# A change to a kernel

A Trainium2 kernel in raw Bass. Each change is traced through the code before it is run; then its result is given, and at the end why.

## The inputs

From the reference program:

~~~python
D_MODEL = 1024
BATCH = 1
SEQ = 2048
DEPTH = 1
DEC_BATCH = 8
DEC_SEQ = 4
PAST_LEN = 2048
PAGE_SIZE = 128
CHUNK = 128
A_GROUPS = 4
A_WIDTH = D_MODEL // 2
A_GROUP_DIM = A_WIDTH // A_GROUPS
HEAD_DIM = 64
B_HEADS = (D_MODEL // 2) // HEAD_DIM
B_KV_HEADS = 2
B_GROUP = B_HEADS // B_KV_HEADS
WINDOW = 128
ROPE_THETA = 10000.0
N_BRANCH = 2
N_GROUPS = 4
EXPERTS_PER_GROUP = 8
N_EXPERTS = N_GROUPS * EXPERTS_PER_GROUP
TOP_K = 2
EXPERT_HIDDEN = D_MODEL // 4
MOE_BLOCK = 128
EPS = 1e-6
Q_WIDTH = B_HEADS * HEAD_DIM
KV_WIDTH = B_KV_HEADS * HEAD_DIM
PROJ_SPLITS = [A_WIDTH, 2 * A_WIDTH, 2 * A_WIDTH + Q_WIDTH, 2 * A_WIDTH + Q_WIDTH + KV_WIDTH, 2 * A_WIDTH + Q_WIDTH + 2 * KV_WIDTH]
PROJ_COLS = 2 * A_WIDTH + Q_WIDTH + 2 * KV_WIDTH + N_BRANCH * D_MODEL
kernel_name = "gated_parallel_chunkmlp_swa_hmoe_step"
_drawn_inputs = setup_inputs
def setup_inputs(seed: int = 0) -> dict:
    key = jax.random.key(seed)
    ks = jax.random.split(key, 32)
    f32 = jnp.float32
    def nrm(k, shape, scale=1.0):
        return jax.random.normal(k, shape, f32) * scale
    L = DEPTH
    D = D_MODEL
    cw = min(WINDOW, PAST_LEN)
    return {
        'x_prompt': nrm(ks[0], (BATCH, SEQ, D)),
        'x_sample': nrm(ks[1], (DEC_BATCH, DEC_SEQ, D)),
        'cache_k': nrm(ks[2], (L, DEC_BATCH, cw, B_KV_HEADS, HEAD_DIM)),
        'cache_v': nrm(ks[3], (L, DEC_BATCH, cw, B_KV_HEADS, HEAD_DIM)),
        'c_prompt': nrm(ks[4], (BATCH, D)),
        'c_sample': nrm(ks[5], (DEC_BATCH, D)),
        'w_ada': nrm(ks[6], (L, D, 6 * D), 0.5 * D ** -0.5),
        'b_ada': nrm(ks[7], (L, 6 * D), 0.02),
        'norm1_g': 1.0 + nrm(ks[8], (L, D), 0.02),
        'w_in': nrm(ks[9], (L, D, PROJ_COLS), D ** -0.5),
        'ln_v_g': 1.0 + nrm(ks[10], (L, A_WIDTH), 0.02),
        'ln_v_b': nrm(ks[11], (L, A_WIDTH), 0.02),
        'w_s': nrm(ks[12], (L, A_GROUPS, CHUNK, CHUNK), CHUNK ** -0.5),
        'b_s': 1.0 + nrm(ks[13], (L, A_GROUPS, CHUNK), 0.02),
        'attn_sinks': nrm(ks[14], (L, B_HEADS), 0.5),
        'w_pa': nrm(ks[15], (L, A_WIDTH, D), A_WIDTH ** -0.5),
        'w_pb': nrm(ks[16], (L, Q_WIDTH, D), Q_WIDTH ** -0.5),
        'w_o': nrm(ks[17], (L, D, D), D ** -0.5),
        'norm2_g': 1.0 + nrm(ks[18], (L, D), 0.02),
        'w_rg': nrm(ks[19], (L, D, N_GROUPS), D ** -0.5),
        'b_rg': nrm(ks[20], (L, N_GROUPS), 0.01),
        'w_re': nrm(ks[21], (L, D, N_EXPERTS), D ** -0.5),
        'b_re': nrm(ks[22], (L, N_EXPERTS), 0.01),
        'w_gate': nrm(ks[23], (L, N_EXPERTS, D, EXPERT_HIDDEN), D ** -0.5),
        'w_up': nrm(ks[24], (L, N_EXPERTS, D, EXPERT_HIDDEN), D ** -0.5),
        'w_down': nrm(ks[25], (L, N_EXPERTS, EXPERT_HIDDEN, D), EXPERT_HIDDEN ** -0.5),
        'normf_g': 1.0 + nrm(ks[26], (D,), 0.02),
    }
def setup_inputs(seed=0):
    import zlib
    import numpy as np
    out = dict(_drawn_inputs(seed))
    spreads = {}
    factors = {'cache_k': 2.884,
     'norm1_g': 2.69,
     'ln_v_g': 2.686,
     'ln_v_b': 2.755,
     'b_s': 8.0,
     'attn_sinks': 63.882,
     'norm2_g': 5.338,
     'b_rg': 8.0,
     'b_re': 8.0,
     'normf_g': 7.669}
    for name, (base, spread) in spreads.items():
        noise = np.random.default_rng([zlib.crc32(name.encode()), seed]).standard_normal(out[name].shape)
        drawn = base * np.exp(spread * noise) if base else spread * noise
        out[name] = __import__('jax').numpy.asarray(drawn.astype(out[name].dtype))
    for name, factor in factors.items():
        out[name] = (out[name] * factor).astype(out[name].dtype)
    return out
~~~

## The kernel

This version passes the check below. Parts that the changes do not touch are left out, as marked.

~~~python
from contextlib import ExitStack
import numpy as np
import concourse.bass as bass
from concourse import mybir
F32 = mybir.dt.float32
F32R = mybir.dt.float32r
I32 = mybir.dt.int32
U32 = mybir.dt.uint32
ALU = mybir.AluOpType
ACT = mybir.ActivationFunctionType
AX_X = mybir.AxisListType.X
P = 128
D = 1024
KD = D // P
SEQ = 2048
PAST = 2048
DEC_B, DEC_T = 8, 4
MS = DEC_B * DEC_T
NT = SEQ // P
TOKENS = SEQ + MS
AW = 512
GROUPS_A = 4
HD = 64
NH = 8
NKV = 2
NC = NH // NKV
WIN = 128
N_GROUPS, PER_GROUP = 4, 8
NE = N_GROUPS * PER_GROUP
# ... lines 30 to 32 left out
MIX_COLS = 2 * AW + NH * HD + 2 * NKV * HD
GATE_A, GATE_B = MIX_COLS, MIX_COLS + D
# ... lines 35 to 50 left out
def constants():
# ... lines 52 to 67 left out
    small = np.zeros((P, 48), np.float32)
# ... lines 69 to 75 left out
def program(nc, a, outs):
    stack = ExitStack()
    with stack:
        def dram(name, shape, dt=F32):
            return nc.dram_tensor(name, shape, dt).ap()
# ... lines 81 to 91 left out
        kept = {
            "counts": stack.enter_context(nc.sbuf_tensor("expert_counts", [P, NE], F32)),
# ... lines 94 to 99 stand in the diff
    def sb(name, shape, dt=F32):
        return ctx.enter_context(nc.sbuf_tensor(name, shape, dt))
    used = []
    def clear():
        nc.clear_and_free_semaphores(used)
        nc.all_engine_barrier()
    ctx.callback(clear)
    def sem(name):
        used.append(nc.alloc_semaphore(name))
        return used[-1]
    return sb, sem
# ... lines 111 to 113 left out
def banks(nc, ctx, name):
    return [ctx.enter_context(nc.psum_tensor(f"{name}{n}", [P, 512], F32)) for n in range(8)]
def three(pe, out, left, right, first=True, last=True):
# ... lines 117 to 120 left out
def sweep_mixers(nc, a, s, kept, outs):
    k_prompt, v_prompt, k_sample, v_sample, chunk_v = outs[2:]
# ... lines 123 to 128 stand in the diff
        with nc.sbuf_tensor("w_ada_slices", [P, KD - 1, 2 * D], F32) as w_ada:
            pass
# ... lines 131 to 140 stand in the diff
        t1 = sb("rope_cos_part", [P, AW])
        t2 = sb("rope_sin_part", [P, AW])
        qr = sb("q_rotated", [P, NC, NKV, HD])
        kr = sb("k_rotated", [P, NKV * HD])
        qT = sb("qT", [P, NC, P])
        kT = sb("kT_prev_cur", [P, 2, P])
# ... lines 147 to 153 stand in the diff
        rope = sb("rope_rows", [P, 2 * HD])
        mask = sb("masks", [P, 2, 2 * P])
        mask_s = sb("mask_sample", [P, P + DEC_T])
# ... lines 157 to 163 left out
        sink_s = sb("sink_sample", [P, NKV])
# ... lines 165 to 171 stand in the diff
        mean_sq, var_eps, half_ready = sem("mean_sq"), sem("var_eps"), sem("half_ready")
# ... lines 173 to 175 left out
        q_done, kv_done, v_done, u_done = sem("q_proj"), sem("kv_proj"), sem("v_proj"), sem("u_proj")
# ... lines 177 to 182 left out
        weighed, pv_done, obT_hi, obT_lo = sem("probs_weighed"), sem("pv"), sem("obT_hi"), sem("obT_lo")
        mixed, oa_ready, oa_turned, oaT_hi, oaT_lo = (sem("mixed"), sem("out_a"), sem("oa_turned"), sem("oaT_hi"), sem("oaT_lo"))
# ... lines 185 to 191 stand in the diff
        c_tanhed, c_silued, c_turned, c_ready = sem("c_tanhed"), sem("c_silued"), sem("c_turned"), sem("c_t_ready")
        ada_summed, ada_rows, ada_stored, spread, mod_ready = sem("ada_summed"), sem("ada_rows"), sem("ada_stored"), sem("mod_spread"), sem("mod_ready")
        w_hi_ready, w_lo_ready = sem("w_hi_ready"), sem("w_lo_ready")
        block = ctx.enter_context(nc.Block())
        S = NT
        R = 1 + DEC_B
# ... lines 198 to 202 left out
        slices = [w_ada[:, k, :] for k in range(KD - 1)] + [sc[:, :, :].rearrange("p h k -> p (h k)")]
# ... lines 204 to 208 left out
        HQ = NKV * NC * DEC_T
# ... lines 210 to 216 left out
        def _(sp):
# ... lines 218 to 224 left out
            for j in range(4):
                rows = slice(32 * j, 32 * j + R)
# ... lines 227 to 242 left out
            def sample_constants():
# ... lines 244 to 252 left out
                with nc.allow_non_contiguous_dma(reason="a few small transposed vectors, once"):
# ... lines 254 to 257 left out
                    for b in range(4):
                        for g in range(NKV):
                            at = b * HQ + g * NC * DEC_T
                            for j in range(2):
                                sp.dma_start(sink_s[at:at + NC * DEC_T, j:j + 1],
                                             by_head[g * NC:(g + 1) * NC, :].unsqueeze(1).to_broadcast([NC, DEC_T, 1])).then_inc(sample_in, 16)
            def stores(i, m):
                sp.wait_ge(lo_ready, i + 1)
                sp.wait_ge(hi_ready, i + 1)
                for n in range(2):
                    dst = s["hT"][bass.ds(i, 1), :, n * D:(n + 1) * D] if not isinstance(i, int) else s["hT"][i:i + 1, :, n * D:(n + 1) * D]
                    sp.dma_start(dst.rearrange("o p (k m) -> p (o k) m", m=P)[:, :, 0:m], hT[n][:, :, 0:m].bitcast(F32)).then_inc(stored_h, 16)
            def rows_b(i):
# ... lines 271 to 284 stand in the diff
            def angles(i, m):
# ... lines 286 to 288 left out
            stores(0, P)
            sample_constants()
# ... lines 291 to 303 stand in the diff
            sp.dma_start(x[0:MS, :], a["x_sample"].rearrange("b t d -> (b t) d")).then_inc(x_in, 16)
# ... lines 305 to 319 stand in the diff
            sp.dma_start(k_sample[0].rearrange("b t g d -> (b t) (g d)"), kr[0:MS, :]).then_inc(stored_kv, 16)
            sp.dma_start(v_sample[0].rearrange("b t g d -> (b t) (g d)"), vv[0:MS, 2, :]).then_inc(stored_kv, 16)
            sp.wait_ge(stored_kv, 64)
            sp.wait_ge(pv_done, NT)
# ... lines 324 to 337 stand in the diff
            pool.memset(ada[:, :], 0.0).then_inc(zeroed, 1)
            pool.memset(gains[:, :], 0.0).then_inc(zeroed, 1)
            pool.memset(t1[:, :], 0.0).then_inc(zeroed, 1)
            pool.memset(half[:, :], -0.5).then_inc(half_ready, 1)
# ... lines 342 to 377 left out
        def _(act):
# ... lines 379 to 417 left out
            def turned(i, m, first):
                act.wait_ge(qk_turned, i + 1)
                nc.scalar.copy(qT[:, :, 0:m], ps[0][:, :].rearrange("p (k m) -> p k m", m=P)[:, :, 0:m]).then_inc(qT_ready, 1)
                if not first:
                    act.wait_ge(k_moved, i)
                nc.scalar.copy(kT[:, 1, 0:m], ps[1][:, 0:m]).then_inc(kT_ready, 1)
            def gelu_u(i, m, first):
                act.wait_ge(u_done, i + 1)
# ... lines 426 to 437 stand in the diff
                    last = nc.scalar.activation(sc[:, h, :], sc[:, h, :], ACT.Exp, scale=HD ** -0.5,
                                                bias=tiny[:, 16 + h:17 + h], accum_out=tiny[:, 32 + h:33 + h])
                last = nc.scalar.activation(tiny[:, 40:48], tiny[:, 24:32], ACT.Exp).then_inc(probs, 1)
            def tile(i, first=False, m_next=P):
# ... lines 442 to 446 left out
                if first:
                    act.wait_ge(ws_turned, 1)
                    nc.scalar.copy(wsT[:, :, :], ps[6][:, :].rearrange("p (g i) -> p g i", i=P)).then_inc(wsT_ready, 1)
                    nc.scalar.copy(wsT_s[:, :, :], ps[7][0:MS, 0:4 * MS].rearrange("p (g i) -> p g i", i=MS)).then_inc(wsT_ready, 1)
                else:
                    back_out(i - 1)
# ... lines 453 to 459 stand in the diff
                act.wait_ge(raw_in[k], 16)
                nc.scalar.copy(w_hi[:, k, :], w_raw[:, k, :]).then_inc(w_hi_ready, 1)
# ... lines 462 to 482 left out
            square(S, MS)
            tile(NT - 1, m_next=MS)
            act.wait_ge(stored_kv, 32)
            values(S, MS, False)
            gelu_v(S, MS)
            back_probs(NT - 1)
# ... lines 489 to 503 stand in the diff
                dve.wait_ge(rrms, i + 1)
# ... lines 505 to 508 left out
            def low(i, m):
                dve.wait_ge(hi_ready, i + 1)
                for n in range(2):
                    last = nc.vector.tensor_tensor(hT[1][:, 4 * n:4 * n + 4, 0:m],
                                                   ps[n][:, :].rearrange("p (k m) -> p k m", m=P)[:, :, 0:m],
                                                   hT[0][:, 4 * n:4 * n + 4, 0:m].bitcast(F32), ALU.subtract)
                last.then_inc(lo_ready, 1)
# ... lines 516 to 554 left out
            def out_a(i, m, b):
                if isinstance(i, int) and i == 0:
                    dve.wait_ge(ada_stored, 64)
                dve.wait_ge(mixed, i + 1)
                dve.wait_ge(u_gelu, i + 1)
                for g in range(GROUPS_A):
                    at = slice(g * P, (g + 1) * P)
# ... lines 562 to 572 stand in the diff
                heads = slice(4 * half, 4 * half + 4)
                at = lambda base: tiny[:, base + 4 * half:base + 4 * half + 4]
                if half == 0:
                    dve.wait_ge(scored, i + 1)
                for n in (2 * half, 2 * half + 1):
# ... lines 578 to 608 left out
            def tile(i, mask_i, first=False, m_next=P, g_next=mod):
# ... lines 610 to 616 left out
                    low_b(i - 1)
# ... lines 618 to 624 stand in the diff
                nc.vector.tensor_tensor(w_lo[:, k, :], w_raw[:, k, :], w_hi[:, k, :].bitcast(F32), ALU.subtract).then_inc(w_lo_ready, 1)
# ... lines 626 to 661 left out
            dve.wait_ge(sample_in, 16 * (3 + GROUPS_A + 4 * NKV * 2))
            tile(NT - 1, mask[:, 1, :], m_next=MS, g_next=mod_s)
            c = queries(S, MS)
            sums(NT - 1)
            dve.wait_ge(stored_kv, 32)
            keys(S, MS, c)
            dve.wait_ge(qk_rot, S + 1)
# ... lines 669 to 674 stand in the diff
                half = slice(g * HD, (g + 1) * HD)
                own = q_apart[half, :, g * NC * DEC_T:(g + 1) * NC * DEC_T].rearrange("p b (c t) -> p c b t", c=NC)
                nc.vector.tensor_copy(own, qT[half, :, 0:MS].rearrange("p c (b t) -> p c b t", b=DEC_B)).then_inc(smp_dve, 1)
            for n in range(2):
# ... lines 679 to 685 stand in the diff
            dve.wait_ge(smp_dve, 7)
            nc.vector.tensor_reduce(tiny[:, 8:10], s_rows, AX_X, ALU.max).then_inc(smp_dve, 1)
            dve.wait_ge(smp_dve, 8)
            nc.vector.scalar_tensor_tensor(out=tiny[:, 8:10], in0=tiny[:, 8:10], scalar=HD ** -0.5, in1=sink_s[:, :],
                                           op0=ALU.mult, op1=ALU.max).then_inc(smp_dve, 1)
            dve.wait_ge(smp_dve, 9)
            nc.vector.tensor_scalar(tiny[:, 16:18], tiny[:, 8:10], -1.0, None, ALU.mult).then_inc(smp_dve, 1)
# ... lines 693 to 695 left out
            nc.vector.tensor_tensor(tiny[:, 32:34], tiny[:, 32:34], tiny[:, 40:42], ALU.add).then_inc(smp_dve, 1)
            dve.wait_ge(smp_dve, 11)
            nc.vector.reciprocal(tiny[:, 48:50], tiny[:, 32:34]).then_inc(smp_dve, 1)
            dve.wait_ge(smp_dve, 12)
            nc.vector.tensor_tensor(s_rows, s_rows, tiny[:, 48:50].unsqueeze(2).to_broadcast([P, 2, P + DEC_T]), ALU.mult).then_inc(smp_dve, 1)
            dve.wait_ge(smp_scored, 2)
            nc.vector.tensor_copy(pT_s, ps[4][:, 0:256]).then_inc(smp_dve, 1)
# ... lines 703 to 714 stand in the diff
            def turn(out, src, m=P):
                return nc.tensor.transpose(out, src, ident[0:m, 0:m])
# ... lines 717 to 829 left out
            for j in (2, 3, 0, 1):
                rows = slice(32 * j, 32 * j + 32)
# ... lines 832 to 852 left out
            for b in range(DEC_B):
                rows = slice(b % 4 * HQ, (b % 4 + 1) * HQ)
# ... lines 855 to 870 left out
            last.then_inc(smp_scored, 1)
def view(t, m, n):
    return t.rearrange("p (k m) -> p k m", m=P)[:, 0:n, 0:m]
def gate_a(nc, a, s, kept, sem, ps, weights, shared):
    with ExitStack() as ctx:
        sb = lambda name, shape, dt=F32: ctx.enter_context(nc.sbuf_tensor(name, shape, dt))
        w, raw, raw_in, raw_hi, raw_lo, raw_used, sample_T, quarter = weights
# ... lines 878 to 884 stand in the diff
        wc = [sb(f"w_ada_part{n}", [P, 4, 512]) for n in range(2)]
# ... lines 886 to 888 left out
# ... lines 889 to 896 stand in the diff
        wc_in, c_ready, ada_done = (sem("ga_wc_in0"), sem("ga_wc_in1")), sem("ga_c_now"), sem("ga_ada")
        bias_in, ada_rows, ada_scaled, ada_stored = sem("ga_bias_in"), sem("ga_ada_rows"), sem("ga_ada_scaled"), sem("ga_ada_stored")
# ... lines 899 to 947 stand in the diff
            for j, part in enumerate(PARTS):
# ... lines 949 to 982 left out
# ... lines 983 to 989 stand in the diff
# ... lines 990 to 992 left out
            nc.scalar.copy(pb[:, 0, 0:Q], ps[6][:, 0:Q]).then_inc(pb_ready, 1)
# ... lines 994 to 1012 left out
        def on_vector(dve):
            def low(ks):
                for k in ks:
# ... lines 1016 to 1030 stand in the diff
                                           op0=ALU.add, op1=ALU.mult).then_inc(ma_ready, 1)
            low(range(KD + 4, KW))
            def condition(i, k, half, before):
                if before is not None:
                    wait_apart(dve, ada_done, before, passed)
                nc.vector.tensor_copy(c_now[half][:, :], kept["c_t"][:, bass.ds(k, 1), :].rearrange("p o r -> p (o r)")).then_inc(c_ready, 1)
# ... lines 1037 to 1054 left out
            for half in range(2):
                dve.wait_ge(ada_done, NT - 1 + half)
                at = slice(half * 512, (half + 1) * 512)
                for j in range(4):
                    rows = slice(32 * j, 32 * j + R)
                    nc.vector.tensor_tensor(sums[rows, at], ps[6 + half][rows, :], sums[rows, at], ALU.add).then_inc(ada_rows, 1)
            dve.wait_ge(ada_rows, 8)
            rows = slice(32 * PARTS.index(SCALE2), 32 * PARTS.index(SCALE2) + R)
# ... lines 1063 to 1065 left out
        def on_tensor(pe):
# ... lines 1067 to 1080 left out
            def tile(i, par, landed):
                h, oa, ob_ = lefts(par)
                pe.wait_ge(tile_in[par], landed)
# ... lines 1084 to 1086 left out
                product(2, oa, KD, 4).then_inc(pa_done, 1)
# ... lines 1088 to 1096 stand in the diff
                                            start=(k == first), stop=(k == last), tile_position=(0, j * MS))
                    if j == 2 and k == last:
                        done.then_inc((gated, pa_done, pb_done)[(KD - 1, KD + 3, KW - 1).index(k)], 1)
                done.then_inc(raw_used, 1)
            def first_tiles():
# ... lines 1102 to 1104 left out
                for k in range(KW):
# ... lines 1106 to 1108 left out
                    if k < KD:
                        done = slice_of(0, h, 0, k, KD)
                    elif k < KD + 4:
                        if k == KD:
                            pe.wait_ge(tile_in[1], 32)
                        done = slice_of(2, oa, KD, k - KD, 4)
                    else:
                        if k == KD + 4:
                            pe.wait_ge(tanhed, 1)
                        done = slice_of(4, ob_, KD + 4, k - KD - 4, 4)
                    if k in (KD - 1, KD + 3, KW - 1):
                        done.then_inc((gated, pa_done, pb_done)[(KD - 1, KD + 3, KW - 1).index(k)], 1)
            def condition(i, half, landed, first=False, last=False):
                pe.wait_ge(wc_in[half], landed)
                pe.wait_ge(c_ready, i + 1)
                for j in range(4):
                    done = nc.tensor.matmul(ps[6 + half][32 * j:32 * j + R, :], c_now[half][:, :], wc[half][:, j, :],
# ... lines 1126 to 1141 left out
def gate_b(nc, a, s, kept, sem, ps, weights, shared, small, ready, early):
    with ExitStack() as ctx:
        sb = lambda name, shape, dt=F32: ctx.enter_context(nc.sbuf_tensor(name, shape, dt))
# ... lines 1145 to 1151 stand in the diff
        mT = [sb(f"merged_T_{n}", [P, D], F32R) for n in ("hi", "lo")]
# ... lines 1153 to 1161 left out
        before = sb("before", [P, P])
        ones = sb("ones", [P, P])
        half = kept["half"]
# ... lines 1165 to 1195 left out
        sample_in, quartered, rows_added, rows_copied = [sem(f"gb_{n}") for n in ("sample_in", "quarters", "rows_added", "rows_copied")]
# ... lines 1197 to 1205 stand in the diff
                if k == 0:
# ... lines 1207 to 1210 left out
                    sp.wait_ge(shared["pb_done"], NT + 1)
# ... lines 1212 to 1218 stand in the diff
                src = s["hT"][bass.ds(i - 1, 1), :, :].rearrange("o p c -> p (o c)")
                sp.dma_start(hb[:, :].bitcast(F32), src).then_inc(h_in, 16)
# ... lines 1221 to 1229 left out
            def stores(i, m=P):
                at = lambda rows: rows[bass.ds((i - 1) * P, P), :] if m == P else rows[NT * P:NT * P + MS, :].rearrange("r (j c) -> j r c", j=4)
                sp.wait_ge(x1_ready, i + 1)
                sp.dma_start(at(s["x1"]), x[:, 0:wide(m)]).then_inc(stored_x1, 16)
                sp.wait_ge(h2_ready, i + 1)
                sp.dma_start(at(s["h2"]), h2[:, 0:wide(m)]).then_inc(stored_h2, 16)
# ... lines 1236 to 1374 left out
            def low(ks):
                for k in ks:
                    dve.wait_ge(raw_hi, KW + k + 1)
                    dve.wait_ge(raw_used, KW + k + 1)
                    nc.vector.tensor_tensor(w(1, k), raw(k), w(0, k).bitcast(F32), ALU.subtract).then_inc(raw_lo, 1)
# ... lines 1380 to 1517 left out
        def on_tensor(pe):
# ... lines 1519 to 1525 left out
            def product(bank, lhs, k0, first=False):
                for k in range(KD):
                    if first:
                        pe.wait_ge(raw_lo, KW + k0 + k + 1)
# ... lines 1530 to 1536 stand in the diff
                    if j == 2 and k == KD - 1:
                        last.then_inc(done, 1)
                last.then_inc(raw_used, 1)
            h_left = lambda h, k: hb[:, (h * KD + k) * P:(h * KD + k + 1) * P]
            def first_gates():
                sample(2, sample_T[:, 0, :], 0, 0, gated)
# ... lines 1543 to 1549 left out
            def gate(i, m):
# ... lines 1551 to 1624 left out
GU = KD * 2 * EH
DOWN = 2 * D
def load_gate_up(sp, a, ring, e, slot, done):
    ww = ring[:, slot * GU:(slot + 1) * GU].rearrange("p (k c) -> p k c", k=KD)
    one = lambda t: t[0, bass.ds(e, 1), :, :].rearrange("o (k p) h -> p (o k) h", p=P)
    sp.dma_start(ww[:, :, 0:EH], one(a["w_gate"])).then_inc(done, 16)
    sp.dma_start(ww[:, :, EH:], one(a["w_up"])).then_inc(done, 16)
# ... lines 1632 to 1638 stand in the diff
    ends = sb("block_ends_f", [P, NE])
    ends_i = sb("block_ends_i", [P, NE], I32)
    m = sb("ended", [P, 2, NE])
# ... lines 1642 to 1647 stand in the diff
        def step(instruction):
# ... lines 1649 to 1651 left out
        number = small[:, 40:41]
        step(nc.vector.memset(zero[:, :], 0.0))
        dve.wait_ge(ready["counted"], NT + 1)
# ... lines 1655 to 1674 left out
        nc.vector.tensor_scalar(lists[:, 0:P], lists[:, 0:P], RING - 1, None, ALU.bitwise_and).then_inc(ready["lists"], 1)
# ... lines 1676 to 1681 left out
def late_rows(ring, spare):
    slot = lambda n: ring[:, n * GU:(n + 1) * GU].rearrange("p (k d) -> p k d", d=D)
    gates = [slot(1)[:, k, :] for k in range(3)]
    rows = [slot(n)[:, k, :] for n in (0, 2, 3) for k in range(4)] + [spare[:, k, :] for k in range(NT + 1 - 12)]
    return (lambda at, m: rows[at][0:m, :]), gates
def experts(nc, a, s, kept, sb, sem, ps, ring, downs, listing, ready, outs):
    lists, ends, rest_cell = listing
    HG = GU // 2
    xg = sb("gathered", [P, 2, D])
    xT = [[sb(f"gathered_T{n}_{part}", [P, KD, P], F32R) for part in ("hi", "lo")] for n in range(2)]
# ... lines 1692 to 1695 left out
    hT = [sb(f"hidden_T{n}", [P, 2, P]) for n in range(2)]
# ... lines 1697 to 1699 left out
    w_in, d_in = ready["w_in"], ready["d_in"]
# ... lines 1701 to 1708 left out
    NB, NX, NS = 4, 8, 12
    g_in, out_stored, late_in = [sem(f"c_pairs_in{k}") for k in range(NB)], sem("c_stored"), [sem(f"c_x1_in{k}") for k in range(2)]
    paired, weighted, summed = sem("c_paired"), sem("c_weighted"), sem("c_summed")
    sumsq, mean, root, done = sem("c_sumsq"), sem("c_mean"), sem("c_root"), sem("c_done")
    xc, (gate, gate_s, gf) = late_rows(ring, ready["spare_rows"])
    sq = ring[:, GU + 3 * D:GU + 4 * D]
# ... lines 1715 to 1717 left out
        src = s["y2"][i * 2 * P:i * 2 * P + 2 * m, :].rearrange("(t k) d -> t k d", k=2)
# ... lines 1719 to 1724 left out
    LAST = 4
    TOTAL, REST = 3, 4
    half = lambda slot: 1 if slot == LAST else slot % 2
# ... lines 1728 to 1759 left out
        def expert(g, slot, first=False):
# ... lines 1761 to 1779 left out
        x1, gates = late_rows(ring, ready["spare_rows"])
# ... lines 1781 to 1791 left out
        rest, total = listed(sp, REST, 0), listed(sp, TOTAL, 0)
# ... lines 1793 to 1801 left out
        for par in range(2):
# ... lines 1803 to 1813 left out
        def gather(b, slot, landed, first=False):
# ... lines 1815 to 1842 left out
        rest = listed(pool, REST, 0)
# ... lines 1844 to 1870 left out
        def weights(b, par, parts=(0, 1)):
# ... lines 1872 to 1929 left out
        rest = listed(act, REST, 0)
# ... lines 1931 to 2018 left out
    def on_tensor(pe):
# ... lines 2020 to 2076 left out
        rest = listed(pe, REST, 0)
# ... lines 2078 to 2097 left out
def finish(nc, a, s, kept, outs):
# ... lines 2099 to 2125 stand in the diff
            b = gate_b(nc, a, s, kept, sem, ps, weights, shared, small, ready, early)
        late["ring"] = sb("expert_gate_up", [P, RING * GU])
        with nc.sbuf_tensor("late_x1", [P, NT + 1 - 12, D], F32) as ready["spare_rows"]:
            pass
        ready["split_weights"] = [[sb(f"gate_up{n}_{part}", [P, GU], F32R) for part in ("hi", "lo")] for n in range(2)]
        downs = sb("expert_down", [P, RING * DOWN])
        e = experts(nc, a, s, kept, sb, sem, ps, late["ring"], downs, listing, ready, outs)
        block = ctx.enter_context(nc.Block())
        @block.sync
        def _(sp):
# ... lines 2136 to 2139 left out
        def _(pool):
# ... lines 2141 to 2144 left out
        def _(act):
# ... lines 2146 to 2149 left out
        def _(dve):
# ... lines 2151 to 2155 left out
        def _(pe):
# ... lines 2157 to 2165 left out
def kernel(**inputs):
# ... lines 2167 to 2173 left out
        a[n.split("_", 1)[1]] = nc.dram_tensor(n, v.shape, mybir.dt.from_np(v.dtype), kind="ExternalInput").ap()
    outs = [nc.dram_tensor(f"out_{i}", shape, F32, kind="ExternalOutput").ap() for i, shape in enumerate(_OUTS)]
# ... lines 2176 to 2178 left out
~~~

## The check

Each version is built for the chip and then run in the instruction-level simulator with its race detector on. The run must end, and the outputs must be finite and agree with the reference within bounds. A version can fail by a data race, a semaphore race, a deadlock, NaN or inf, wrong values, a read of memory that it has not written, or a refusal by the build. The simulator fills memory that was never written with NaN and refuses most reads of bytes that still belong to an earlier tile. The race detector takes semaphore waits and drains, with what follows from them, as order. Queue order serves between TensorE's matmuls and transposes, except in the row-tile case below; on another engine it does not order a compute instruction's write after an earlier compute instruction's read, whatever the distance. It also counts as data races, when nothing orders them, two engines on one PSUM bank and 32-partition quadrant, reads included; two matmuls from different row tiles of one tiling mode into one bank and quadrant; and two Pool instructions in which different Q7 cores both read or both write the same 16 partitions, the cores being counted from each operand's start partition. A wait on an engine's compute instruction covers its earlier compute instructions. Most reads of SBUF or PSUM bytes last written under another tensor's name are refused, padding included.

## Change 1, to the kernel above

~~~diff
--- before.py
+++ after.py
@@ -94,6 +94,13 @@
             "ident": stack.enter_context(nc.sbuf_tensor("identity", [P, P], F32)),
             "c_t": stack.enter_context(nc.sbuf_tensor("silu_c_T", [P, KD, 1 + DEC_B], F32)),
         }
+        sb, sem = tools(nc, stack)
+        kept["small"] = sb("small", [P, 48])
+        kept["half"] = sb("minus_half_row", [P, 1])
+        kept["rms"] = sb("rms_c", [P, 4, 4])
+        kept["lists"] = list_tables(sb)
+        kept["raw_in"], kept["first_h"] = [sem(f"g_raw_in{n}") for n in range(2 * KD)], sem("ga_first_h")
+        kept["gates"] = gate_places(nc)
         sweep_mixers(nc, a, s, kept, outs)
         finish(nc, a, s, kept, outs)
 def tools(nc, ctx):
@@ -123,6 +130,8 @@
     with ExitStack() as ctx:
         sb, sem = tools(nc, ctx)
         ps = banks(nc, ctx, "mix")
+        raws, _, sample_T, first_h = kept["gates"]
+        gate_raw = lambda k: raws[k // KD][:, k % KD, :]
         with nc.sbuf_tensor("w_mix_raw", [P, KD, MIX_COLS], F32) as w_raw:
             pass
         w_lo = sb("w_mix_lo", [P, KD, MIX_COLS], F32R)
@@ -131,10 +140,13 @@
         w_hi = sb("w_mix_hi", [P, KD, MIX_COLS], F32R)
         assert (KD - 1) * 2 * D <= KD * MIX_COLS
         wa = (w_hi, w_lo)
+        sq = sb("squares", [P, D])
         x = sb("x_rows", [P, D])
+        mod = sb("mod_prompt", [P, 2, D])
+        assert 2 * KD * MIX_COLS + 4 * D == 4 * KD * D
+        sb("place_of_sample_T", [P, 2 * KD * MS])
+        mod_s = sb("mod_sample", [MS, 2, D])
         hT = [sb(f"hT_{n}", [P, KD, P], F32R) for n in ("hi", "lo")]
-        mod = sb("mod_prompt", [P, 2, D])
-        mod_s = sb("mod_sample", [MS, 2, D])
         u = sb("u_rows", [P, AW])
         v = sb("v_rows", [P, AW])
         ln = sb("ln_rows", [P, 2, AW])
@@ -147,7 +159,6 @@
         vv = sb("v_prev_cur_next", [P, 3, NKV * HD])
         sc = sb("scores", [P, NH, 2 * P])
         pT = sb("probs_T", [P, 2 * NH, P])
-        obT_f = sb("out_b_T_sample", [P, 4, MS])[:, :, :]
         oa = sb("out_a_rows", [P, AW])
         oaT = sb("out_a_T", [P, 2, AW], F32R)
         obT = sb("out_b_T", [P, 2, AW], F32R)
@@ -165,7 +176,6 @@
         tiny = sb("tiny", [P, 64])
         stats = sb("ln_stats", [P, 8])
         half = sb("minus_half", [P, 1])
-        sq = sb("squares", [P, D])
         x_in, rope_in, const_in = sem("x_in"), sem("rope_in"), sem("const_in")
         sample_in = sem("sample_consts_in")
         d_front, d_back, d_norm = sem("dve_front_steps"), sem("dve_back_steps"), sem("dve_norm_steps")
@@ -185,7 +195,7 @@
         stored_h, stored_oa, stored_ob, stored_kv = sem("stored_h"), sem("stored_oa"), sem("stored_ob"), sem("stored_kv")
         ws_zeroed, ws_ready, ws_turned, wsT_ready = sem("w_s_zeroed"), sem("w_s_ready"), sem("w_s_turned"), sem("w_s_T_ready")
         cache_in, vnew_in = sem("cache_in"), sem("v_new_in")
-        smp_turned, smp_scored, smp_dve, smp_max, smp_out = [sem(f"sample_{n}") for n in ("turned", "pe", "dve", "max", "out")]
+        smp_turned, smp_scored, smp_dve, smp_max, smp_kept = [sem(f"sample_{n}") for n in ("turned", "pe", "dve", "max", "kept")]
         passed = sem("waits_passed")
         c_in, ident_in, bias_in, zeroed = sem("c_in"), sem("ident_in"), sem("b_ada_in"), sem("cond_zeroed")
         ada_in, raw_in = [sem(f"w_ada_in{k}") for k in range(KD)], [sem(f"w_mix_in{k}") for k in range(KD)]
@@ -271,14 +281,10 @@
                 sp.wait_ge(obT_lo, i + 1)
                 dst = s["oT"][bass.ds(i, 1), 1, :, :] if not isinstance(i, int) else s["oT"][i:i + 1, 1, :, :]
                 sp.dma_start(dst.rearrange("o p c -> p (o c)"), obT[:, :, :].rearrange("p n c -> p (n c)").bitcast(F32)).then_inc(stored_ob, 16)
-            def rows_a(i, m):
+            def rows_a(i):
                 sp.wait_ge(oaT_lo, i + 1)
                 dst = s["oT"][bass.ds(i, 1), 0, :, :] if not isinstance(i, int) else s["oT"][i:i + 1, 0, :, :]
-                if m == P:
-                    sp.dma_start(dst.rearrange("o p c -> p (o c)"), oaT[:, :, :].rearrange("p n c -> p (n c)").bitcast(F32)).then_inc(stored_oa, 16)
-                else:
-                    sp.dma_start(dst.rearrange("o p (c m) -> p (o c) m", m=P)[:, :, 0:m],
-                                 oaT[:, :, :].rearrange("p n (k m) -> p (n k) m", m=P)[:, :, 0:m].bitcast(F32)).then_inc(stored_oa, 16)
+                sp.dma_start(dst.rearrange("o p c -> p (o c)"), oaT[:, :, :].rearrange("p n c -> p (n c)").bitcast(F32)).then_inc(stored_oa, 16)
             def ahead(i):
                 sp.wait_ge(h_turned, i)
                 sp.dma_start(x[:, :], tok(a["x_prompt"][0], i, P)).then_inc(x_in, 16)
@@ -291,13 +297,13 @@
             angles(1, P)
             ahead(2)
             stores(1, P)
-            rows_a(0, P)
+            rows_a(0)
             with sp.Fori(1, NT - 2) as i:
                 angles(i + 1, P)
                 rows_b(i - 1)
                 ahead(i + 2)
                 stores(i + 1, P)
-                rows_a(i, P)
+                rows_a(i)
             angles(NT - 1, P)
             rows_b(NT - 3)
             sp.wait_ge(h_turned, NT)
@@ -305,15 +311,14 @@
             for t, src in ((ck, "cache_k"), (cv, "cache_v")):
                 sp.dma_start(t, a[src][0].rearrange("b r g d -> r b (g d)")).then_inc(cache_in, 16)
             stores(NT - 1, P)
-            rows_a(NT - 2, P)
+            rows_a(NT - 2)
             angles(S, MS)
             sp.wait_ge(qk_rot, NT)
             sp.wait_ge(vb_ready, NT)
             sp.dma_start(k_prompt[0, 0].rearrange("r g d -> r (g d)"), kr[:, :]).then_inc(stored_kv, 16)
             sp.dma_start(v_prompt[0, 0].rearrange("r g d -> r (g d)"), vv[:, 2, :]).then_inc(stored_kv, 16)
             rows_b(NT - 2)
-            stores(S, MS)
-            rows_a(NT - 1, P)
+            rows_a(NT - 1)
             rows_b(NT - 1)
             sp.wait_ge(qk_rot, S + 1)
             sp.wait_ge(vb_ready, S + 1)
@@ -324,14 +329,20 @@
             sp.dma_start(v_new, v_sample[0].rearrange("b t g d -> t b (g d)")).then_inc(vnew_in, 16)
             sp.wait_ge(ln_ready, S + 1)
             sp.dma_start(chunk_v[0].rearrange("b t w -> (b t) w"), v[0:MS, :]).then_inc(stored_kv, 16)
-            rows_a(S, MS)
-            sp.wait_ge(obT_lo, S + 1)
-            sp.dma_start(s["oT"][S, 1].rearrange("p (c m) -> p c m", m=P)[:, :, 0:MS],
-                         obT[:, :, :].rearrange("p n (k m) -> p (n k) m", m=P)[:, :, 0:MS].bitcast(F32)).then_inc(stored_ob, 16)
+            sp.wait_ge(u_done, S + 1)
+            sp.wait_ge(stored_h, 32 * NT)
+            for k, src in enumerate(gate_slices(a)):
+                sp.dma_start(gate_raw(k), src).then_inc(kept["raw_in"][k], 16)
+                if k == 1:
+                    sp.wait_ge(smp_kept, 1)
+                    sp.dma_start(first_h[:, 1, :].bitcast(F32), s["hT"][0]).then_inc(kept["first_h"], 16)
+            for c in range(NC):
+                for g in range(NKV):
+                    k, h = KD + 4 + c, g * NC + c
+                    sp.dma_start(gate_raw(k)[g * HD:(g + 1) * HD], a["w_pb"][0, h * HD:(h + 1) * HD, :]).then_inc(kept["raw_in"][k], 16)
             sp.wait_ge(stored_kv, 80)
-            sp.wait_ge(stored_h, 32 * (NT + 1))
-            sp.wait_ge(stored_oa, 16 * (NT + 1))
-            sp.wait_ge(stored_ob, 16 * (NT + 1))
+            sp.wait_ge(stored_oa, 16 * NT)
+            sp.wait_ge(stored_ob, 16 * NT)
         @block.gpsimd
         def _(pool):
             pool.memset(c_wide, 0.0).then_inc(zeroed, 1)
@@ -426,12 +437,11 @@
                 if not first:
                     act.wait_ge(oa_ready, i)
                 nc.scalar.activation(u[0:m, :], ps[2][0:m, :], ACT.Gelu_apprx_tanh).then_inc(u_gelu, 1)
-            def out_a(i, m, first):
+            def out_a(i, first):
                 act.wait_ge(oa_turned, i + 1)
                 if not first:
                     act.wait_ge(stored_oa, i * 16)
-                view = lambda t: t.rearrange("p (k m) -> p k m", m=P)[:, :, 0:m]
-                nc.scalar.copy(view(oaT[:, 0, :]), view(ps[2][:, :])).then_inc(oaT_hi, 1)
+                nc.scalar.copy(oaT[:, 0, :], ps[2][:, :]).then_inc(oaT_hi, 1)
             def softmax(i):
                 for h in range(NH):
                     act.wait_ge(maxed, i * 2 + 1 + h // 4)
@@ -453,7 +463,7 @@
                 keep_v(i, first)
                 gelu_u(i, P, first)
                 high(i + 1, m_next)
-                out_a(i, P, first)
+                out_a(i, first)
                 softmax(i)
                 keep_k(i)
             def high_w(k):
@@ -489,15 +499,11 @@
             turned(S, MS, False)
             back_out(NT - 1)
             gelu_u(S, MS, False)
-            out_a(S, MS, False)
             act.wait_ge(smp_max, 1)
             for j in range(2):
                 nc.scalar.activation(s_rows[:, j, :], s_rows[:, j, :], ACT.Exp, scale=HD ** -0.5,
                                      bias=tiny[:, 16 + j:17 + j], accum_out=tiny[:, 32 + j:33 + j])
             nc.scalar.activation(tiny[:, 40:42], tiny[:, 24:26], ACT.Exp).then_inc(probs, 1)
-            act.wait_ge(smp_out, 1)
-            act.wait_ge(stored_ob, 16 * NT)
-            nc.scalar.copy(obT[:, 0, :].rearrange("p (k m) -> p k m", m=P)[:, :, 0:MS], obT_f).then_inc(obT_hi, 1)
         @block.vector
         def _(dve):
             def norm(i, m, g):
@@ -562,11 +568,9 @@
                     last = nc.vector.scalar_tensor_tensor(out=oa[0:m, at], in0=ps[3][0:m, at], scalar=b[0:m, g:g + 1],
                                                           in1=u[0:m, at], op0=ALU.add, op1=ALU.mult)
                 last.then_inc(oa_ready, 1)
-            def low_a(i, m):
+            def low_a(i):
                 dve.wait_ge(oaT_hi, i + 1)
-                view = lambda t: t.rearrange("p (k m) -> p k m", m=P)[:, :, 0:m]
-                nc.vector.tensor_tensor(view(oaT[:, 1, :]), view(ps[2][:, :]), view(oaT[:, 0, :]).bitcast(F32),
-                                        ALU.subtract).then_inc(oaT_lo, 1)
+                nc.vector.tensor_tensor(oaT[:, 1, :], ps[2][:, :], oaT[:, 0, :].bitcast(F32), ALU.subtract).then_inc(oaT_lo, 1)
             def softmax(i, mask_i, half):
                 c = Count(i, 8)
                 c.n = 3 * half
@@ -618,7 +622,7 @@
                 out_a(i, P, bs)
                 low(i + 1, m_next)
                 softmax(i, mask_i, 0)
-                low_a(i, P)
+                low_a(i)
                 softmax(i, mask_i, 1)
             def low_w(k):
                 dve.wait_ge(w_hi_ready, k + 1)
@@ -669,6 +673,7 @@
             nc.vector.memset(q_apart, 0.0).then_inc(smp_dve, 1)
             norm_v(S, MS, c, lambda: back_probs(NT - 1))
             low_b(NT - 1)
+            nc.vector.tensor_tensor(sample_T[:, 0:KD, :], hT[0][:, :, 0:MS].bitcast(F32), hT[1][:, :, 0:MS].bitcast(F32), ALU.add).then_inc(smp_kept, 1)
             dve.wait_ge(smp_dve, 1)
             dve.wait_ge(qT_ready, S + 1)
             for g in range(NKV):
@@ -679,7 +684,8 @@
                 dve.wait_ge(smp_turned, n + 1)
                 nc.vector.tensor_copy(ckT[:, 4 * n:4 * n + 4, :], ps[6 + n][:, :].rearrange("p (b r) -> p b r", b=4)).then_inc(smp_dve, 1)
             out_a(S, MS, bs_s)
-            low_a(S, MS)
+            dve.wait_ge(oa_turned, S + 1)
+            nc.vector.tensor_copy(sample_T[:, KD:KD + 4, :], ps[2][:, :].rearrange("p (k m) -> p k m", m=P)[:, :, 0:MS]).then_inc(smp_kept, 1)
             dve.wait_ge(smp_scored, 1)
             for j in range(2):
                 nc.vector.tensor_tensor(s_rows[:, j, :], ps[4 + j][:, 0:P + DEC_T], mask_s[:, :], ALU.add).then_inc(smp_dve, 1)
@@ -703,12 +709,9 @@
             nc.vector.tensor_copy(pT2_s, ps[5][0:DEC_T, 0:256]).then_inc(smp_dve, 1)
             dve.wait_ge(smp_scored, 3)
             for g in range(NKV):
-                src = ps[6][g * HD:(g + 1) * HD, 0:DEC_B * HQ].rearrange("p (b g c t) -> p g c b t", b=DEC_B, g=NKV, c=NC)[:, g]
-                last = nc.vector.tensor_copy(obT_f[g * HD:(g + 1) * HD, :, :].rearrange("p c (b t) -> p c b t", t=DEC_T), src)
-            last.then_inc(smp_out, 1)
-            dve.wait_ge(obT_hi, S + 1)
-            view = lambda t: t.rearrange("p (k m) -> p k m", m=P)[:, :, 0:MS]
-            nc.vector.tensor_tensor(view(obT[:, 1, :]), obT_f, view(obT[:, 0, :]).bitcast(F32), ALU.subtract).then_inc(obT_lo, 1)
+                rows = slice(g * HD, (g + 1) * HD)
+                src = ps[6][rows, 0:DEC_B * HQ].rearrange("p (b g c t) -> p g c b t", b=DEC_B, g=NKV, c=NC)[:, g]
+                nc.vector.tensor_copy(sample_T[rows, KD + 4:, :].rearrange("p c (b t) -> p c b t", t=DEC_T), src).then_inc(smp_kept, 1)
         @block.tensor
         def _(pe):
             ident = kept["ident"]
@@ -878,7 +881,8 @@
         Q = D // 4
         KW = KD + 8
         assert KW == 2 * KD
-        hb = sb("h_parts", [P, 2, 2 * D], F32R)
+        hb = kept["gates"][3]
+        sb("place_of_h_parts", [P, 2, 2 * D])
         ob = sb("mixer_parts", [P, 2, 2, 2 * AW], F32R)
         R = 1 + DEC_B
         PARTS = (GATE1, SHIFT2, SCALE2, GATE2)
@@ -889,8 +893,7 @@
         pb = sb("pb_rows", [P, 2, D])
         tg = sb("tanh_rows", [P, D])
         c_now = [sb(f"c_now{n}", [P, R]) for n in range(2)]
-        sample_h, sample_o, summed = sem("ga_sample_h"), sem("ga_sample_o"), sem("ga_sample_summed")
-        first_h, tile_in = sem("ga_first_h"), (sem("ga_tile_in0"), sem("ga_tile_in1"))
+        first_h, tile_in = kept["first_h"], (sem("ga_tile_in0"), sem("ga_tile_in1"))
         gated, pa_done, pb_done = sem("ga_gate"), sem("ga_pa"), sem("ga_pb")
         tanhed, ma_ready, pb_ready = sem("ga_tanh"), sem("ga_ma"), sem("ga_pb_rows")
         stored_ma, stored_pb = (sem("ga_st_ma0"), sem("ga_st_ma1")), (sem("ga_st_pb0"), sem("ga_st_pb1"))
@@ -899,49 +902,26 @@
         passed = sem("ga_waits_passed")
         shared.update(gated=gated, pa_done=pa_done, pb_done=pb_done, tanhed=tanhed, ma_ready=ma_ready, pb_ready=pb_ready,
                       stored_ma=stored_ma, stored_pb=stored_pb, ada_rows=ada_rows, ada_stored=ada_stored)
-        landed = lambda k: 16 * (k // 8 + 1) + (16 if k >= KD + 4 else 0)
-        def slices():
-            for k in range(KD):
-                yield a["w_in"][0, k * P:(k + 1) * P, GATE_A:GATE_A + D]
-            for k in range(4):
-                yield a["w_pa"][0, k * P:(k + 1) * P, :]
+        landed = lambda k: 32 if k >= KD + 4 else 16
         def on_sync(sp):
-            def load_h(tile, par, m, done=None):
+            def load_h(tile, par):
                 src = s["hT"][bass.ds(tile, 1), :, :].rearrange("o p c -> p (o c)")
-                sp.dma_start(view(hb[:, par, :], m, 16).bitcast(F32), view(src, m, 16)).then_inc(done or tile_in[par], 16)
-            def load_o(tile, par, m, done=None):
+                sp.dma_start(hb[:, par, :].bitcast(F32), src).then_inc(tile_in[par], 16)
+            def load_o(tile, par):
                 for n in range(2):
                     src = s["oT"][bass.ds(tile, 1), n, :, :].rearrange("o p c -> p (o c)")
-                    sp.dma_start(view(ob[:, par, n, :], m, 8).bitcast(F32), view(src, m, 8)).then_inc(done or tile_in[par], 16)
+                    sp.dma_start(ob[:, par, n, :].bitcast(F32), src).then_inc(tile_in[par], 16)
             def load(i, par):
-                if isinstance(i, int) and i == 2:
-                    sp.wait_ge(summed, 3)
-                else:
+                if not isinstance(i, int) or i > 2:
                     sp.wait_ge(pb_done, i - 1)
-                load_h(i - 1, par, P)
-                load_o(i - 1, par, P)
+                load_h(i - 1, par)
+                load_o(i - 1, par)
             def load_ada(k, half, done=None):
                 if done is not None:
                     sp.wait_ge(ada_done, done)
                 src = a["w_ada"][0, bass.ds(k * P, P), PARTS[0] * D:].rearrange("p (a c) -> p a c", a=4)
                 sp.dma_start(wc[half][:, :, :], src[:, :, half * 512:(half + 1) * 512]).then_inc(wc_in[half], 16)
-            for k, src in enumerate(slices()):
-                if k >= 8:
-                    sp.wait_ge(raw_hi, k - 7)
-                sp.dma_start(raw(k), src).then_inc(raw_in[k % 8], 16)
-                if k == 0:
-                    load_h(NT, 0, MS, sample_h)
-                    load_h(0, 1, P, first_h)
-                if k == 4:
-                    load_o(NT, 0, MS, sample_o)
-                if k == KD:
-                    load_o(0, 1, P)
-            for c in range(NC):
-                k = KD + 4 + c
-                sp.wait_ge(raw_hi, k - 7)
-                for g in range(NKV):
-                    h = g * NC + c
-                    sp.dma_start(raw(k)[g * HD:(g + 1) * HD], a["w_pb"][0, h * HD:(h + 1) * HD, :]).then_inc(raw_in[k % 8], 16)
+            load_o(0, 1)
             load_ada(0, 0)
             load_ada(0, 1)
             load(2, 0)
@@ -983,7 +963,7 @@
         def on_scalar(act):
             def high(ks):
                 for k in ks:
-                    act.wait_ge(raw_in[k % 8], landed(k))
+                    act.wait_ge(raw_in[k], landed(k))
                     nc.scalar.copy(w(0, k), raw(k)).then_inc(raw_hi, 1)
             high(range(KD + 4))
             act.wait_ge(raw_used, KD)
@@ -1016,15 +996,7 @@
                     dve.wait_ge(raw_hi, k + 1)
                     dve.wait_ge(raw_used, k + 1)
                     nc.vector.tensor_tensor(w(1, k), raw(k), w(0, k).bitcast(F32), ALU.subtract).then_inc(raw_lo, 1)
-            dve.wait_ge(sample_h, 16)
-            parts = view(hb[:, 0, :].bitcast(F32), MS, 16)
-            nc.vector.tensor_tensor(sample_T[:, 0:KD, :], parts[:, 0:KD, :], parts[:, KD:, :], ALU.add).then_inc(summed, 1)
-            low(range(4))
-            dve.wait_ge(sample_o, 32)
-            for n in range(2):
-                parts = view(ob[:, 0, n, :].bitcast(F32), MS, 8)
-                nc.vector.tensor_tensor(sample_T[:, KD + 4 * n:KD + 4 * n + 4, :], parts[:, 0:4, :], parts[:, 4:, :], ALU.add).then_inc(summed, 1)
-            low(range(4, KD + 4))
+            low(range(KD + 4))
             dve.wait_ge(tanhed, 1)
             dve.wait_ge(raw_used, KD + 4)
             nc.vector.scalar_tensor_tensor(out=ma[:, 0, 0:Q], in0=tg[:, 0:Q], scalar=1.0, in1=ps[7][:, 0:Q],
@@ -1088,9 +1060,7 @@
                 pe.wait_ge(pb_ready, i)
                 product(4, ob_, KD + 4, 4).then_inc(pb_done, 1)
             def sample(k):
-                if k in (0, KD):
-                    pe.wait_ge(summed, 3 if k else 1)
-                pe.wait_ge(raw_in[k % 8], landed(k))
+                pe.wait_ge(raw_in[k], landed(k))
                 bank, first, last = (4, 0, KD - 1) if k < KD else (7, KD, KD + 3) if k < KD + 4 else (6, KD + 4, KW - 1)
                 for j in range(4):
                     done = nc.tensor.matmul(ps[bank][j * MS:(j + 1) * MS, 0:Q], sample_T[:, k, :], raw(k)[:, j * Q:(j + 1) * Q],
@@ -1145,7 +1115,7 @@
         KW = 2 * KD
         w, raw, raw_in, raw_hi, raw_lo, raw_used, sample_T, quarter = weights
         Q = D // 4
-        used = lambda k: 48 if k % 8 >= 4 else 32
+        used = lambda k: 32 if k >= KD + 4 else 16
         tg = sb("tanh_b", [P, D])
         mb = sb("merged", [P, D])
         hb = sb("h_parts_b", [P, 2 * D], F32R)
@@ -1197,9 +1167,9 @@
         passed = sem("gb_waits_passed")
         def split_weights(act, ks):
             for k in ks:
-                act.wait_ge(raw_in[k % 8], landed(k))
+                act.wait_ge(raw_in[k], landed(k))
                 nc.scalar.copy(w(0, k), raw(k)).then_inc(raw_hi, 1)
-        landed = lambda k: used(k) + 16 * (k // 8 + 1)
+        landed = lambda k: used(k) + 16
         shared["split_gate"] = lambda act: split_weights(act, range(KD))
         def on_sync(sp):
             def slice_in(k):
@@ -1212,7 +1182,7 @@
                 if k >= 8:
                     sp.wait_ge(raw_hi, KW + k - 7)
                 src = a["w_in"][0, k * P:(k + 1) * P, GATE_B:GATE_B + D] if k < KD else a["w_o"][0, (k - KD) * P:(k - KD + 1) * P, :]
-                sp.dma_start(raw(k), src).then_inc(raw_in[k % 8], 16)
+                sp.dma_start(raw(k), src).then_inc(raw_in[k], 16)
             def load_h(i, first=False):
                 if not first:
                     sp.wait_ge(gated, i)
@@ -1530,7 +1500,7 @@
                     last = slice_of(bank, lhs, k0, k)
                 return last
             def sample(bank, lhs, k0, k, done):
-                pe.wait_ge(raw_in[(k0 + k) % 8], landed(k0 + k))
+                pe.wait_ge(raw_in[k0 + k], landed(k0 + k))
                 for j in range(4):
                     last = nc.tensor.matmul(ps[bank][j * MS:(j + 1) * MS, 0:Q], lhs, raw(k0 + k)[:, j * Q:(j + 1) * Q],
                                             start=(k == 0), stop=(k == KD - 1), tile_position=(0, j * MS))
@@ -1632,7 +1602,7 @@
 def load_down(sp, a, ring, e, slot, done):
     ww = ring[:, slot * DOWN:(slot + 1) * DOWN].rearrange("p (k c) -> p k c", k=2)
     sp.dma_start(ww, a["w_down"][0, bass.ds(e, 1), :, :].rearrange("o (k p) d -> p (o k) d", p=P)).then_inc(done, 16)
-def list_blocks(nc, kept, sb, sem, ps, small, ready):
+def list_tables(sb):
     ni = sb("blocks_i", [P, NE], I32)
     n = sb("blocks_f", [P, NE])
     zero = sb("zeros_l", [P, NE])
@@ -1642,6 +1612,25 @@
     f = sb("fields_f", [P, 8])
     lists = sb("block_lists", [1, 3 * P], I32)
     rest = sb("pairs_after_first", [1, 1], I32)
+    return ni, n, zero, ends, ends_i, m, f, lists, rest
+def gate_places(nc):
+    with ExitStack() as ctx:
+        split, raws = [], []
+        for m in ("gate", "out"):
+            with nc.sbuf_tensor(f"w_{m}_raw", [P, KD, D], F32) as w_raw:
+                raws.append(w_raw)
+            lo, hi = [ctx.enter_context(nc.sbuf_tensor(f"w_{m}_{n}", [P, KD, D], F32R)) for n in ("lo", "hi")]
+            split.append((hi, lo))
+        sample_T = ctx.enter_context(nc.sbuf_tensor("sample_T", [P, 2 * KD, MS], F32))
+        h_parts = ctx.enter_context(nc.sbuf_tensor("h_parts", [P, 2, 2 * D], F32R))
+        return raws, split, sample_T, h_parts
+def gate_slices(a):
+    for k in range(KD):
+        yield a["w_in"][0, k * P:(k + 1) * P, GATE_A:GATE_A + D]
+    for k in range(4):
+        yield a["w_pa"][0, k * P:(k + 1) * P, :]
+def list_blocks(nc, kept, sem, ps, small, ready):
+    ni, n, zero, ends, ends_i, m, f, lists, rest = kept["lists"]
     step_done, listed, moved = sem("l_step"), sem("l_listed"), sem("l_moved")
     def on_vector(dve):
         count = [0]
@@ -2099,27 +2088,22 @@
     with ExitStack() as ctx:
         sb, sem = tools(nc, ctx)
         ps = banks(nc, ctx, "fin")
-        small = sb("small", [P, 48])
-        kept["half"] = sb("minus_half_row", [P, 1])
+        small = kept["small"]
         ready = {n: sem(n) for n in ("o_done", "scattered", "counted", "stored_x1", "stored_h2", "lists")}
         ready["w_in"], ready["d_in"] = [sem(f"e_w_in{n}") for n in range(RING)], [sem(f"e_down_in{n}") for n in range(RING)]
-        ready["rms"] = sb("rms_c", [P, 4, 4])
-        *listing, list_vector, list_tensor = list_blocks(nc, kept, sb, sem, ps, small, ready)
+        ready["rms"] = kept["rms"]
+        *listing, list_vector, list_tensor = list_blocks(nc, kept, sem, ps, small, ready)
         late = {}
         def early(sp, gated):
             sp.wait_ge(gated, NT + 1)
             for e in range(2):
                 load_gate_up(sp, a, late["ring"], e, e, ready["w_in"][e])
         with ExitStack() as gates:
-            split, raws = [], []
-            for m in ("gate", "out"):
-                with nc.sbuf_tensor(f"w_{m}_raw", [P, KD, D], F32) as w_raw:
-                    raws.append(w_raw)
-                lo, hi = [gates.enter_context(nc.sbuf_tensor(f"w_{m}_{n}", [P, KD, D], F32R)) for n in ("lo", "hi")]
-                split.append((hi, lo))
+            gates.enter_context(nc.sbuf_tensor("place_of_gates", [P, 4 * KD * D + 2 * KD * MS], F32))
+            raws, split, sample_T, _ = kept["gates"]
             weights = (lambda part, k: split[k // KD][part][:, k % KD, :], lambda k: raws[k // KD][:, k % KD, :],
-                       [sem(f"g_raw_in{n}") for n in range(8)], sem("g_raw_hi"), sem("g_raw_lo"), sem("g_raw_used"),
-                       gates.enter_context(nc.sbuf_tensor("sample_T", [P, 2 * KD, MS], F32)),
+                       kept["raw_in"], sem("g_raw_hi"), sem("g_raw_lo"), sem("g_raw_used"),
+                       sample_T,
                        lambda rows: rows[NT * P:NT * P + MS, :].rearrange("r (j c) -> (r j) c", j=4))
             shared = {}
             g = gate_a(nc, a, s, kept, sem, ps, weights, shared)
~~~

### Trace

1. The hunks, in order.
 - `program`: `small`, `half`, `rms`, list tables, 16 `raw_in` semaphores, `first_h` and the gate addresses move to program level.
 - Sweep allocation: `sq`, `mod`, `mod_s` are reordered, `place_of_sample_T` is added, `obT_f` is dropped.
 - `smp_out` becomes `smp_kept`.
 - Sync: `rows_a` loses its sample form; the sample stores of h, oa and ob go; gate weights and first h are prefetched.
 - Scalar and vector: the sample hi/lo copies of oaT and obT go; DVE writes `sample_T`.
 - `gate_a`: fixed `hb`, no slice loads, no `summed`, new `landed`.
 - `gate_b`: `raw_in[k]` replaces `raw_in[k % 8]`, with a new `used`.
 - Lists and `finish`: allocation is taken out, `place_of_gates` is added.

2. Addresses, in fp32 columns from the common base. `gate_places` closes each raw before allocating lo. Gate raw and lo are therefore 0..8191, hi 8192..16383, out raw and lo 16384..24575, out hi to 32767, `sample_T` 32768..33279 and `h_parts` 33280..37375.
 The sweep has MIX_COLS 1792, so `w_lo` is 0..14335 and `w_hi` runs to 28671. Then `sq` ends at 29695, `x` at 30719 and `mod` at 32767. `place_of_sample_T` has 16*32 = 512 columns, to 33279. `mod_s` ends at 35327 and `hT` hi and lo at 37375.
 The assert gives 28672 + 4096 = 32768, which holds. `h_parts[:, 1]` lies exactly on `hT`, and `h_parts[:, 0]` on `mod_s`.

3. Is the base the same in `finish`? Its former allocations before the gates were `small`, `half`, `rms` and the list tables, and all are now made before the sweep. `place_of_gates` holds 32768 + 512 columns, and `place_of_h_parts` is the next allocation in `gate_a`. The addresses match, and nothing else is allocated over them while these two are open.

4. Space in the sweep. The program level adds about 682 columns, the place adds 512 and `obT_f` returns 128, so roughly 4.3 KB net. The printed tensors come to about 202.6 KB against 212992 bytes (about 208 KiB usable, by the Trainium skill's page on SBUF). Lines 157 to 163 are left out, so the total cannot be formed exactly. The printed names there need mainly `wsT` (512 columns) and `wsT_s` (128), which leaves room.

5. Do the gate weight DMAs overwrite something live? Raws 0..7 hit `w_lo`, and raws 8..15 hit `w_hi` from 16384 to 24575. `sp.wait_ge(u_done, S + 1)` comes first. The ACT and DVE orders place q, kv and v before u, and PE matmuls complete in program order. The projection code in lines 717 to 829 is left out. If u is the last projection, as all printed orders suggest, every weight read is finished. `mod`, `x` and `sq`, where sample scratch might lie, are outside both ranges.

6. The prefetch of h tile 0 writes the `hT` bytes. Their readers are the stores, the projections, DVE's `low` and the new DVE sum. `stored_h >= 32*NT` covers all 16 stores, the DRAM write of tile 0 included. `u_done` covers PE. `smp_kept >= 1` can only be met first by the sum, since later increments come from the same engine after it. The later reader uses the name `h_parts`, which is also the name written.

7. The DVE sum reads `hT[1]`, which DVE itself wrote in `low(S, MS)`. The Trainium skill's VectorE page warns that same-engine read-after-write needs a wait, and no `lo_ready` wait is printed here. However, `queries(S)`, `keys(S)` and `norm_v(S)` depend on PE projections that consume the low part. PE cannot have finished them without the lo increment, so the order follows through `q_done` and `v_done`. `hT[0]` is covered by `hi_ready` inside `low`. Only columns 0:32 are read, and they were written.

8. Sample oa: DVE waits `oa_turned >= S+1`, then copies `ps[2]` viewed [P,4,128], columns 0:32, to `sample_T[:, 8:12]`. ACT's gelu read of bank 2 precedes `oa_ready`, because `out_a` waits `u_gelu`. PE turns oa after `oa_ready`. No ACT access of bank 2 remains after that. The old path waited at the same place through ACT, so no cycle appears.

9. Sample ob: for g = 0 and 1, rows 0:64 and 64:128, `ps[6]` goes to `sample_T[rows, 12:]` after `smp_scored >= 3`. Both sides are [64, 4, 8, 4]. Slices 0..7, 8..11 and 12..15 fill all 16, so nothing remains unwritten.

10. Could a left-out line wait on a removed count: `oaT_*`, `obT_*` at S+1, or `stored_h` at 32*(NT+1)? Printed consumers of reuse wait only on the preceding tile, for example `stored_oa, i * 16`. The final waits on Sync drop to 16*NT, matching 16 stores each. SP's wait on `smp_kept` needs only DVE progress past `low_b(NT-1)`, whose store `rows_b` is issued without waiting for anything later. No deadlock is visible.

11. The last DVE increments of `smp_kept` have no waiter, yet `clear` runs over that semaphore and `gate_a` reads `sample_T` without a wait. The order rests on the end of `nc.Block()` and the all-engine barrier. Formerly SP's wait on `obT_lo` covered this tail. The clear has no barrier of its own before it, so the passing code already needs the block end to join the engines. Whether that join drains DVE is not printed. It remains a residual risk.

12. Semaphore values across phases. Slice k < 12 gets one DMA (16) and k >= 12 gets two (32), equal to `landed`. In `gate_b`, `used(k) + 16` gives 32 or 48. The kept semaphores are outside the sweep's `used` list, so its clear spares them while DMAs are in flight. The removed `raw_hi` waits guarded shared semaphores only; each slice has its own address and semaphore. `w(1, k)` overwrites raw k only after `raw_hi` and `raw_used`.

13. `load(2, 0)` lost its `summed` wait. `h_parts[:, 0]` and `ob[:, 0]` have no earlier reader in this phase now, and `mod_s` ended before the barrier. Tile NT of `hT` and `oT` is no longer stored, and printed loads stop at tile NT-1, since samples use `sample_T`.

14. Weighing: no certain fault was found. The riskiest new access is the DMA over `hT`, closed by `sp.wait_ge(smp_kept, 1)` together with the `u_done` and `stored_h` waits. The unwaited tail of `smp_kept` and hidden aliases of sample scratch are what could still fail. The forecast is that it passes.

Verdict before the run: it passes the check (chance of passing: 77 in 100).

### Result

The version passed the check. It also gave the right result on a Trainium2 chip.

## Why change 1 passed

A near version read memory that it had not written, or went out of bounds:

~~~text
RuntimeError: Attempt to read data for sbuf tensor w_gate_raw (id: 63) accessed memory that's potentially conflicting with
  - gate_weights_early (line 132, 
~~~

From that version to this one:

~~~diff
--- before.py
+++ after.py
@@ -101,4 +101,5 @@
         kept["lists"] = list_tables(sb)
         kept["raw_in"], kept["first_h"] = [sem(f"g_raw_in{n}") for n in range(2 * KD)], sem("ga_first_h")
+        kept["gates"] = gate_places(nc)
         sweep_mixers(nc, a, s, kept, outs)
         finish(nc, a, s, kept, outs)
@@ -130,7 +131,6 @@
         sb, sem = tools(nc, ctx)
         ps = banks(nc, ctx, "mix")
-        with nc.sbuf_tensor("gate_weights_early", [P, 2, 2, KD * D], F32) as early:
-            pass
-        gate_raw = lambda k: early[:, k // KD, 0, k % KD * D:(k % KD + 1) * D]
+        raws, _, sample_T, first_h = kept["gates"]
+        gate_raw = lambda k: raws[k // KD][:, k % KD, :]
         with nc.sbuf_tensor("w_mix_raw", [P, KD, MIX_COLS], F32) as w_raw:
             pass
@@ -145,8 +145,6 @@
         mod = sb("mod_prompt", [P, 2, D])
         assert 2 * KD * MIX_COLS + 4 * D == 4 * KD * D
-        sample_T = sb("sample_T_early", [P, 2 * KD, MS])
+        sb("place_of_sample_T", [P, 2 * KD * MS])
         mod_s = sb("mod_sample", [MS, 2, D])
-        with nc.sbuf_tensor("first_h_early", [P, 2 * D], F32) as first_h:
-            pass
         hT = [sb(f"hT_{n}", [P, KD, P], F32R) for n in ("hi", "lo")]
         u = sb("u_rows", [P, AW])
@@ -338,5 +336,5 @@
                 if k == 1:
                     sp.wait_ge(smp_kept, 1)
-                    sp.dma_start(first_h[:, :], s["hT"][0]).then_inc(kept["first_h"], 16)
+                    sp.dma_start(first_h[:, 1, :].bitcast(F32), s["hT"][0]).then_inc(kept["first_h"], 16)
             for c in range(NC):
                 for g in range(NKV):
@@ -884,5 +882,6 @@
         KW = KD + 8
         assert KW == 2 * KD
-        hb = sb("h_parts", [P, 2, 2 * D], F32R)
+        hb = kept["gates"][3]
+        sb("place_of_h_parts", [P, 2, 2 * D])
         ob = sb("mixer_parts", [P, 2, 2, 2 * AW], F32R)
         R = 1 + DEC_B
@@ -1615,4 +1614,15 @@
     rest = sb("pairs_after_first", [1, 1], I32)
     return ni, n, zero, ends, ends_i, m, f, lists, rest
+def gate_places(nc):
+    with ExitStack() as ctx:
+        split, raws = [], []
+        for m in ("gate", "out"):
+            with nc.sbuf_tensor(f"w_{m}_raw", [P, KD, D], F32) as w_raw:
+                raws.append(w_raw)
+            lo, hi = [ctx.enter_context(nc.sbuf_tensor(f"w_{m}_{n}", [P, KD, D], F32R)) for n in ("lo", "hi")]
+            split.append((hi, lo))
+        sample_T = ctx.enter_context(nc.sbuf_tensor("sample_T", [P, 2 * KD, MS], F32))
+        h_parts = ctx.enter_context(nc.sbuf_tensor("h_parts", [P, 2, 2 * D], F32R))
+        return raws, split, sample_T, h_parts
 def gate_slices(a):
     for k in range(KD):
@@ -2090,13 +2100,9 @@
                 load_gate_up(sp, a, late["ring"], e, e, ready["w_in"][e])
         with ExitStack() as gates:
-            split, raws = [], []
-            for m in ("gate", "out"):
-                with nc.sbuf_tensor(f"w_{m}_raw", [P, KD, D], F32) as w_raw:
-                    raws.append(w_raw)
-                lo, hi = [gates.enter_context(nc.sbuf_tensor(f"w_{m}_{n}", [P, KD, D], F32R)) for n in ("lo", "hi")]
-                split.append((hi, lo))
+            gates.enter_context(nc.sbuf_tensor("place_of_gates", [P, 4 * KD * D + 2 * KD * MS], F32))
+            raws, split, sample_T, _ = kept["gates"]
             weights = (lambda part, k: split[k // KD][part][:, k % KD, :], lambda k: raws[k // KD][:, k % KD, :],
                        kept["raw_in"], sem("g_raw_hi"), sem("g_raw_lo"), sem("g_raw_used"),
-                       gates.enter_context(nc.sbuf_tensor("sample_T", [P, 2 * KD, MS], F32)),
+                       sample_T,
                        lambda rows: rows[NT * P:NT * P + MS, :].rearrange("r (j c) -> (r j) c", j=4))
             shared = {}
~~~

The early weight DMA could most easily have broken on the tensor's name. Sync now fills the gate slices during the sweep, while ACT, DVE and PE read them in `gate_a`. The check states the rule: most reads of bytes last written under another tensor's name are refused.

The near version wrote through `gate_weights_early` and read through `w_gate_raw`. Its message names both, with the read of `w_gate_raw` as the one refused. The addresses were evidently meant to coincide.

Here `kept["gates"] = gate_places(nc)` makes the tensors once, and both sides use those handles: `gate_raw = lambda k: raws[k // KD][:, k % KD, :]` in the sweep and `raws, split, sample_T, _ = kept["gates"]` in `finish`. `sample_T` and `h_parts` (as `first_h`, then `hb`) are shared in the same way.

Because `gate_places` frees its tensors, `place_of_sample_T`, `place_of_gates` and `place_of_h_parts` reserve the bytes. Recounted in columns from the common base, `sample_T` is 32768 to 33279, and `h_parts[:, 1]` is 35328 to 37375, exactly the two `hT` tensors.

The live bytes underneath are guarded by `sp.wait_ge(u_done, S + 1)`, `sp.wait_ge(stored_h, 32 * NT)` and, for `hT`, `sp.wait_ge(smp_kept, 1)`.

The trace in hindsight. The forecast was right. Steps 2, 3 and 6 decided it: matching addresses, the same base, and guards before the overwrite. Step 6 checked the name only for `h_parts`; for `w_gate_raw`, the tensor in the near version's message, no step did, so the main risk was closed only by address.

The result settles, for the check, the doubts of step 11 (unwaited `smp_kept` increments before the clear) and step 14 (hidden aliases of sample scratch). Step 4's total, step 5's claim that u is the last projection, step 7's order through `queries`, `keys` and `norm_v`, and step 10's reuse waits rested partly on left-out lines.

To carry over. When a change prefetches data in one phase for another phase to read, check that writer and reader use the same tensor handle as well as the same bytes. Where that handle was freed, check that a placeholder holds its place and that waits cover every live tensor beneath it.
